# A change to a kernel

A Trainium2 kernel in Tile. Each change is traced through the code before it is run; then its result is given, and at the end why.

## The inputs

From the reference program:

~~~python
D_MODEL = 1024
BATCH = 1
SEQ = 256
DEPTH = 2
HEAD_DIM = 64
ROPE_THETA = 10000.0
SWA_HEADS = 16
SWA_KV_HEADS = 4
SWA_WINDOW = 128
SWA_BLOCK = 128
SWA_Q = SWA_HEADS * HEAD_DIM
SWA_KV = SWA_KV_HEADS * HEAD_DIM
SWA_IN = SWA_Q + 2 * SWA_KV
NSA_HEADS = 16
NSA_KV_HEADS = 4
CMP_LEN = 32
CMP_STRIDE = 16
CMP_HIDDEN = 256
SEL_BLOCK = 64
SEL_TOPN = 16
NSA_WINDOW = 512
NSA_QCHUNK = 32
SEL_FORCE = 1e4
NSA_Q = NSA_HEADS * HEAD_DIM
NSA_KV = NSA_KV_HEADS * HEAD_DIM
NSA_IN = NSA_Q + 6 * NSA_KV + 3 * NSA_HEADS
D_FF = 3584
N_EXPERTS = 8
TOP_K = 2
DN_ALPHA = (2 * DEPTH) ** 0.25
DN_BETA = (8 * DEPTH) ** -0.25
LN_EPS = 1e-5
NEG_INF = -1e30
N_EVEN = (DEPTH + 1) // 2
N_ODD = DEPTH // 2
kernel_name = 'hybrid_swa_sink_nsa_moe_deepnorm'
~~~

The reference program's inputs, by name, type and shape:

~~~text
x: float32 [1, 256, 1024]
a_w_in: float32 [1, 1024, 1536]
a_w_out: float32 [1, 1024, 1024]
a_sinks: float32 [1, 16]
b_w_in: float32 [1, 1024, 2608]
b_w_out: float32 [1, 1024, 1024]
b_cmp_pos_k: float32 [1, 32, 64]
b_cmp_pos_v: float32 [1, 32, 64]
b_cmp_k_w1: float32 [1, 2048, 256]
b_cmp_k_w2: float32 [1, 256, 64]
b_cmp_v_w1: float32 [1, 2048, 256]
b_cmp_v_w2: float32 [1, 256, 64]
ffn_w_gate: float32 [1, 1024, 3584]
ffn_w_up: float32 [1, 1024, 3584]
ffn_w_down: float32 [1, 3584, 1024]
moe_router: float32 [1, 1024, 8]
moe_w_gate: float32 [1, 8, 1024, 3584]
moe_w_up: float32 [1, 8, 1024, 3584]
moe_w_down: float32 [1, 8, 3584, 1024]
ln_gain: float32 [2, 2, 1024]
ln_bias: float32 [2, 2, 1024]
~~~

## The kernel

This version passes the check below. Parts that the changes do not touch are left out, as marked.

~~~python
from contextlib import ExitStack
import numpy as np
import concourse.bass as bass
import concourse.tile as tile
from concourse import mybir
from concourse._compat import with_exitstack
F32 = mybir.dt.float32
F32R = mybir.dt.float32r
BF16 = mybir.dt.bfloat16
I32 = mybir.dt.int32
AF = mybir.ActivationFunctionType
OP = mybir.AluOpType
AX = mybir.AxisListType
P = 128
S = 256
NT = S // P
D = 1024
KT = D // P
HD = 64
NH = 16
NKV = 4
G = NH // NKV
# ... lines 23 to 25 left out
NE = 8
CMP_LEN = 32
CMP_STRIDE = 16
NCMP = (S - CMP_LEN) // CMP_STRIDE + 1
CP = 16
CMP_HID = 256
SWA_IN = 1536
NSA_IN = 2608
SCALE = HD ** -0.5
ALPHA = 4 ** 0.25
# ... lines 36 to 43 stand in the diff
    inv = f32(1.0) / (f32(10000.0) ** (np.arange(0, HD, 2, dtype=f32) / f32(HD)))
# ... lines 45 to 57 stand in the diff
    c = np.arange(CP)[None, :]
    seen = ((CMP_STRIDE * c + CMP_LEN - 1 <= np.arange(S)[:, None]) & (c < NCMP)) * 1.0
    cmp_mask = np.stack([np.where(seen > 0, 0.0, NEG), seen], 1)
    fl = np.concatenate([eye, np.broadcast_to(j, (P, P)), np.broadcast_to(np.arange(NE)[None, :], (P, NE)),
                         np.full((P, 1), -0.5), (i // CP == np.arange(8)[None, :]) * 1.0], 1)
    return {"rope": rope.astype(f32), "cbf": bf.astype(bf16), "cf": fl.astype(f32),
            "cmask": cmp_mask.astype(f32)}
@with_exitstack
def trunk(ctx: ExitStack, tc: tile.TileContext, a, out, dbg=None):
    nc = tc.nc
    dbg = dbg or {}
    PE, ACT, DVE, POOL, SP = nc.tensor, nc.scalar, nc.vector, nc.gpsimd, nc.sync
    const = ctx.enter_context(tc.tile_pool(name="const", bufs=1))
    act = ctx.enter_context(tc.tile_pool(name="act", bufs=1))
    wts = ctx.enter_context(tc.tile_pool(name="wts", bufs=1))
# ... lines 73 to 127 stand in the diff
        PE.matmul(ps, xh, wl, start=False, stop=False)
        PE.matmul(ps, xl, wh, start=False, stop=last)
    def gemm(ps, T, part, k0, kt, cols=slice(None)):
        wh, wl = part
        for k in range(wh.shape[1]):
            mm3(ps, (T[0][:, k0 + k, :], T[1][:, k0 + k, :]), (wh[:, k, cols], wl[:, k, cols]),
                k0 + k == 0, k0 + k == kt - 1)
    def new_T():
        return tuple(act.tile([P, KT, P], F32R, name=n, tag=n, bufs=2) for n in ("Th", "Tl"))
    def transposed(src):
        T = new_T()
        for h in range(2):
            ps = bank().rearrange("p (k t) -> p k t", k=4)
            for k in range(4):
                PE.transpose(ps[:, k, :], src[:, (4 * h + k) * P:(4 * h + k + 1) * P], ident)
            split(T[0][:, 4 * h:4 * h + 4, :], T[1][:, 4 * h:4 * h + 4, :], ps)
        return T
    class Lazy(dict):
        def __init__(self, make):
            super().__init__()
            self.make = make
# ... lines 149 to 174 stand in the diff
            gens = [g for g in gens if next(g, gens) is not gens]
    def together_gen(*gens):
        gens = list(gens)
        while gens:
            gens = [g for g in gens if next(g, gens) is not gens]
            yield
    def run(*gens):
        for g in gens:
            yield from g
    class Norm:
        def __init__(self, xs, i, j):
            self.xs = xs
            self.at = i, j
            self.pre = [act.tile([P, D], F32, name="x", tag="x", bufs=4) for _ in range(NT)]
            self.st = [act.tile([P, 2, 6], F32, name="st", bufs=2) for _ in range(NT)]
        def load(self, gain, bias):
            i, j = self.at
            self.gain, self.bias = gain, bias
# ... lines 193 to 199 stand in the diff
            s = slice(h * 512, (h + 1) * 512)
            DVE.scalar_tensor_tensor(self.pre[t][:, s], self.xs[t][:, s], ALPHA, ps, op0=OP.mult, op1=OP.add)
            self.stats(t, h)
        def stats(self, t, h):
            DVE.bn_stats(self.st[t][:, h, :], self.pre[t][:, h * 512:(h + 1) * 512])
        def apply(self, t):
            mv = act.tile([P, 4], F32, name="mv", bufs=2)
            DVE.bn_aggr(mv[:, 0:2], self.st[t])
            DVE.tensor_scalar_add(mv[:, 2:3], mv[:, 1:2], EPS)
            POOL.tensor_tensor(mv[:, 3:4], mv[:, 2:3], mhalf, op=OP.pow)
            for h in range(2):
                s = slice(h * 512, (h + 1) * 512)
# ... lines 212 to 234 stand in the diff
        DVE.tensor_tensor(A, A, B, op=OP.add)
        return A
    def four_T(src):
        pb = bank().rearrange("p (k t) -> p k t", k=4)
# ... lines 239 to 251 stand in the diff
        k = rotate(pool, ps, t, NKV)
        kd = pool.tile([P, 2, NKV, 2, HD], F32R, name="kd", tag="p", bufs=PB)
# ... lines 254 to 273 stand in the diff
        def add(j):
# ... lines 275 to 281 stand in the diff
                    j == 0, j == KT - 1)
# ... lines 283 to 297 stand in the diff
    def plan_swiglu(w):
        back = None
        for wg, wu, wd in w:
            for c in range(NFC):
                f = slice(c * FC, (c + 1) * FC)
                plan(wg[:, f])
                plan(wu[:, f])
                if back is not None:
                    plan(back)
                back = wd[f, :]
# ... lines 308 to 316 left out
    plan(w1s[1], False)
    plan(wb[:, KW + 280:KW + 560])
    plan(w1s[2], False)
    plan(w1s[3], False)
    for c in (0, 512):
        plan(wb[:, c:c + 512])
    for h in range(2):
        plan(wo[:, h * 512:(h + 1) * 512])
# ... lines 325 to 330 stand in the diff
    SP.dma_start(nsink[:, 0, :], a["a_sinks"].to_broadcast([P, NH]))
    DVE.tensor_scalar_mul(nsink[:, 1, :], nsink[:, 0, :], -1.0)
    with tc.tile_pool(name="swa", bufs=1) as pool:
        PT, PB = 6, 6
        kT = pool.tile([P, 2, NKV, S], F32R, name="kT")
        v = pool.tile([P, NT, NKV, HD], F32, name="v")
        qT = [pool.tile([P, NH, P], F32R, name=f"qT{t}") for t in range(NT)]
        def keys_values(ps, t):
            ps = ps.rearrange("p (h d) -> p h d", d=HD)
            ts = slice(t * P, (t + 1) * P)
            ACT.activation(v[:, t], ps[:, NKV:, :], AF.Copy)
            yield from keys(pool, kT[:, 0, :, ts], kT[:, 1, :, ts], ps[:, :NKV, :], t)
# ... lines 343 to 350 stand in the diff
                      skip_group_check=True)
            for i in range(2):
# ... lines 353 to 366 stand in the diff
                DVE.tensor_scalar(p[:, i, :], p[:, i, :], mx[:, 5, i:i + 1], None, op0=OP.mult)
            yield
            pb = bank()[:, :2 * nk]
            for k in range(t + 1):
                for i in range(2):
# ... lines 372 to 378 stand in the diff
                for i in range(2):
                    n = 2 * k + i
                    PE.matmul(po[i * HD:(i + 1) * HD, :P], v[:, k, g, :], pt[:, n * P:(n + 1) * P],
# ... lines 382 to 396 stand in the diff
            if whole:
                parts = take(2)
                for t in range(n):
                    for i, part in enumerate(parts):
                        gemm(ps[t], Ts[t], part, i * KT // 2, KT)
            else:
                for i in range(2):
                    part, = take()
                    for t in range(n):
                        gemm(ps[t], Ts[t], part, i * KT // 2, KT)
        def down(c, hTs, ys, last, between=None):
            def add(t, i, part):
                for k in range(2):
                    for o in range(2):
                        mm3(ys[t][o], (hTs[t][0][:, 2 * i + k, :], hTs[t][1][:, 2 * i + k, :]),
                            (part[0][:, k, o * 512:(o + 1) * 512], part[1][:, k, o * 512:(o + 1) * 512]),
                            c == 0 and i + k == 0, c == NFC - 1 and i + k == 2)
            if last is None:
                for i in range(2):
                    part, = take()
                    for t in range(n):
                        add(t, i, part)
                    if i == 0 and between:
                        between()
            else:
                if between:
                    between()
                parts = take(2)
# ... lines 425 to 432 stand in the diff
            for c in range(NFC):
                gs = [bank() for _ in range(n)]
                gate_up(gs, Ts, c == 0)
                hs = []
                for t in range(n):
# ... lines 438 to 457 left out
                if ys is None:
                    ys = [[bank() for _ in range(2)] for _ in range(n)]
                follow(c)
                back = (lambda between=None, c=c, hTs=hTs, ys=ys, last=last:
                        down(c, hTs, ys, last if c == NFC - 1 else None, between))
# ... lines 463 to 481 stand in the diff
            ACT.dma_start(posn[:, k, :], a[pos][0].rearrange("(k s) d -> k (s d)", s=2))
        wk2 = pool.tile([P, 2, 2, HD], F32, name="wk2")
        wv2 = pool.tile([P, 2, HD], F32, name="wv2")
        for e in range(2):
            ACT.dma_start(wk2[:, :, e, :], a["b_cmp_k_w2"][0].rearrange("(k p) d -> p k d", p=P))
        ACT.dma_start(wv2, a["b_cmp_v_w2"][0].rearrange("(k p) d -> p k d", p=P))
        gate = pool.tile([P, NT, NH, 3], F32, name="gate")
        kT = pool.tile([P, 2, NKV, 2, S], F32R, name="kT")
        v = pool.tile([P, NT, 2, NKV, HD], F32, name="v")
        qT = [pool.tile([P, NH, P], F32R, name=f"qT{t}") for t in range(NT)]
        kcc = pool.tile([P, NKV, 2, CP], F32R, name="kcc")
        vcc = pool.tile([P, 2, 4, 2, HD], F32, name="vcc")
        cT = [pool.tile([P, NKV, S], F32, name="cT", tag="p", bufs=PB) for _ in range(2)]
        def blocks_in(ps, t):
            ps = ps.rearrange("p (h d) -> p h d", d=HD)
            ds = []
            for k in range(2):
                src = rotate(pool, ps[:, :NKV, :], t, NKV) if k == 0 else ps[:, NKV:, :]
                d = pool.tile([P, NKV, 2, HD], F32, name="d", tag="pt", bufs=PT)
                ACT.activation(d, twice(src), AF.Copy)
                ds.append(d)
            yield
            for k in range(2):
                (ACT.copy if k else DVE.tensor_copy)(cT[k][:, :, t * P:(t + 1) * P], four_T(ds[k]))
        def compress():
# ... lines 507 to 514 left out
                X = pool.tile([P, CMP_LEN // 2, NKV, CP], F32, name="X", tag="p", bufs=PB)
# ... lines 516 to 559 left out
            pb = bank().rearrange("p (u d) -> p u d", d=HD)
# ... lines 561 to 568 left out
        def selected(ps, t):
            ps = ps.rearrange("p (h d) -> p h d", d=HD)
            ts = slice(t * P, (t + 1) * P)
            ACT.activation(v[:, t, 0], ps[:, NKV:, :], AF.Copy)
            yield from keys(pool, kT[:, 0, :, 0, ts], kT[:, 1, :, 0, ts], ps[:, :NKV, :], t)
        def window(ps, t):
            ts = slice(t * P, (t + 1) * P)
            ACT.activation(v[:, t, 1].rearrange("p g d -> p (g d)")[:, :24], ps[:, 256:], AF.Copy)
            yield from keys(pool, kT[:, 0, :, 1, ts], kT[:, 1, :, 1, ts],
                            ps[:, :256].rearrange("p (h d) -> p h d", d=HD), t)
        def window_gates(ps, t):
            ACT.activation(v[:, t, 1].rearrange("p g d -> p (g d)")[:, 24:], ps[:, :232], AF.Copy)
            gt = gate[:, t].rearrange("p h b -> p (h b)")
            DVE.tensor_scalar_max(gt, ps[:, 232:], -80.0)
            ACT.activation(gt, gt, AF.Exp, scale=-1.0)
# ... lines 584 to 693 stand in the diff
    rt = moe.tile([P, KT, NE], F32, name="rt")
    rt2 = moe.tile([P, KT, 2, NE], F32R, name="rt2")
    ACT.dma_start(rt, a["moe_router"][0].rearrange("(k p) e -> p k e", p=P))
# ... lines 697 to 707 stand in the diff
        DVE.tensor_tensor(lg[:, t, :], ps[:, :NE], low, op=OP.add)
    def b8(x):
        return x.unsqueeze(2).to_broadcast([P, NT, NE])
    io = iota8.unsqueeze(1).to_broadcast([P, NT, NE])
    top = moe.tile([P, 2, NT], F32, name="top")
    hot = moe.tile([P, 2, NT, NE], F32, name="hot")
    tmp = moe.tile([P, NT, NE], F32, name="tmp")
# ... lines 715 to 718 left out
        DVE.scalar_tensor_tensor(tmp, tmp, 100.0, io, op0=OP.mult, op1=OP.add)
        DVE.tensor_reduce(idx, tmp, axis=AX.X, op=OP.min)
# ... lines 721 to 730 left out
    ps = bank()
    slot = moe.tile([P, NT, NE], F32, name="slot")
# ... lines 733 to 738 left out
    ps = bank()
# ... lines 740 to 742 left out
    count = moe.tile([P, 1], I32, name="count")
# ... lines 744 to 754 left out
    DVE.tensor_tensor(gates, gates, tmp, op=OP.add)
    norm = Norm(xs, 1, 1)
    acc = norm.pre
    for t in range(NT):
        ACT.activation(acc[t], xs[t], AF.Copy, scale=ALPHA)
    norm.load(*(act.tile([P, D], F32, name="x", tag="x", bufs=4) for _ in range(2)))
    class Expert:
        def __init__(self, slot_e, gate_e):
            self.slot, self.gate = slot_e, gate_e
        def gather(self):
# ... lines 765 to 776 left out
            ps = bank()
            for t in range(NT):
                PE.transpose(ps[:, t * P:(t + 1) * P], pick[:, t, :].bitcast(F32), ident)
            self.back = moe.tile([P, NT, P], F32R, name="back", bufs=2)
            ACT.activation(self.back, ps[:, :NT * P].rearrange("p (t q) -> p t q", t=NT), AF.Copy)
            ps = bank()
            for t in range(NT):
# ... lines 784 to 799 stand in the diff
    def job(e):
        def follow(c):
            if c == NFC - 2 and e + 1 < len(experts):
                experts[e + 1].gather()
        return Lazy(lambda t: experts[e].T), follow, experts[e].combine
    swiglu(moe, [job(e) for e in range(len(experts))], 1, 2)
    if dbg.get("over", True):
        over = nc.values_load(count[0:1, :], min_val=0, max_val=S)
        with tc.If(over > CAP):
            DVE.tensor_scalar_add(slot, slot, -float(CAP))
            with tc.For_i(0, NE, 1) as e:
                own_e = moe.tile([P, 2, NT, 1], F32, name="own_e")
                DVE.tensor_copy(own_e[:, 0], slot[:, :, bass.ds(e, 1)])
# ... lines 813 to 820 stand in the diff
    for t in range(NT):
        for h in range(2):
            norm.stats(t, h)
        norm.apply(t)
        SP.dma_start(out[0, t * P:(t + 1) * P, :], acc[t])
# ... lines 826 to 843 left out
~~~

## The check

Each version is built for the chip and then run in the instruction-level simulator with its race detector on. The run must end, and the outputs must be finite and agree with the reference within bounds. A version can fail by a data race, a semaphore race, a deadlock, NaN or inf, wrong values, a read of memory that it has not written, or a refusal by the build. The simulator fills memory that was never written with NaN and refuses most reads of bytes that still belong to an earlier tile. Tile gives a tile its slot at its first write; tiles of one tag take their slots in the order in which the code first writes them, while other ready work may be reordered; a deadlock over slots is found when the kernel is built. The race detector takes semaphore waits and drains, with what follows from them, as order. Queue order serves between TensorE's matmuls and transposes, except in the row-tile case below; on another engine it does not order a compute instruction's write after an earlier compute instruction's read, whatever the distance. It also counts as data races, when nothing orders them, two engines on one PSUM bank and 32-partition quadrant, reads included; two matmuls from different row tiles of one tiling mode into one bank and quadrant; and two Pool instructions in which different Q7 cores both read or both write the same 16 partitions, the cores being counted from each operand's start partition. A wait on an engine's compute instruction covers its earlier compute instructions. Most reads of SBUF or PSUM bytes last written under another tensor's name are refused, padding included.

## Change 1, to the kernel above

~~~diff
--- before.py
+++ after.py
@@ -36,8 +36,9 @@
 EPS = 1e-5
 NEG = -1e30
 CAP = 128
-RAW = 5
+RING = 10
 MORE = 4
+LAG = 3
 def constants():
     import ml_dtypes
     f32, bf16 = np.float32, ml_dtypes.bfloat16
@@ -45,13 +46,12 @@
     ang = np.arange(S, dtype=f32)[:, None] * inv[None, :].astype(f32)
     cos, sin = np.cos(ang).astype(f32), np.sin(ang).astype(f32)
     rope = np.stack([np.concatenate([cos, cos], 1), np.concatenate([-sin, sin], 1)], 1)
+    rope = np.concatenate([rope, rope * f32(SCALE)], 1)
     i, j = np.arange(P)[:, None], np.arange(P)[None, :]
     tri = np.where(j <= i, 0.0, NEG)
     upper = np.where(j > i, 0.0, NEG)
-    full = np.zeros((P, P))
     masks = np.stack([np.concatenate([tri] * 4, 1),
-                      np.concatenate([upper, tri] * 2, 1),
-                      np.concatenate([full, tri] * 2, 1)], 1)
+                      np.concatenate([upper, tri] * 2, 1)], 1)
     eye = np.eye(P)
     before = (i < j) * 1.0
     bf = np.concatenate([eye, before, np.ones((P, P)), masks.reshape(P, -1)], 1)
@@ -73,55 +73,64 @@
     psum = ctx.enter_context(tc.tile_pool(name="psum", bufs=8, space=bass.MemoryType.PSUM))
     def bank(dtype=F32):
         return psum.tile([P, 512], dtype, name="ps", tag="ps")
-    cbf = const.tile([P, 3 * P + 3 * 512], BF16, name="cbf")
+    cbf = const.tile([P, 3 * P + 2 * 512], BF16, name="cbf")
     cf = const.tile([P, 2 * P + NE + 9], F32, name="cf")
-    rope = const.tile([P, NT, 2, HD], F32, name="rope")
+    rope = const.tile([P, NT, 4, HD], F32, name="rope")
     cmask = const.tile([P, NT, 2, CP], F32, name="cmask")
     xs = [act.tile([P, D], F32, name="x", tag="x", bufs=4) for _ in range(NT)]
-    SP.dma_start(cf, a["cf"])
-    for t in range(NT):
-        SP.dma_start(xs[t], a["x"][0, t * P:(t + 1) * P, :])
+    SP.dma_start(cf[:, :P], a["cf"][:, :P])
+    SP.dma_start(xs[0], a["x"][0, :P, :])
     ident, iota, iota8, mhalf, own = (
         cf[:, :P], cf[:, P:2 * P], cf[:, 2 * P:2 * P + NE], cf[:, 2 * P + NE:2 * P + NE + 1], cf[:, 2 * P + NE + 1:])
     identb, before, ones = cbf[:, :P], cbf[:, P:2 * P], cbf[:, 2 * P:3 * P]
-    mask_tri, mask_band, mask_full = (cbf[:, 3 * P + 512 * k:3 * P + 512 * (k + 1)] for k in range(3))
+    mask_tri, mask_band = (cbf[:, 3 * P + 512 * k:3 * P + 512 * (k + 1)] for k in range(2))
     def split(hi, lo, src):
         ACT.activation(hi, src, AF.Copy)
         DVE.tensor_tensor(lo, src, hi.bitcast(F32), op=OP.subtract)
     PART = 2048
-    order, ready = [], []
-    state = {"fed": 0, "used": 0, "last": 0, "raws": 0, "more": None}
-    LIVE = 3
-    def new_raw():
-        state["raws"] += 1
+    order, raws, ready, taken = [], [], [], []
+    state = {"loaded": 0, "spare": 2, "ahead": 4, "more": None, "there": 0}
+    def slot8k():
         pool, n = state["more"] or (None, 0)
-        if state["raws"] % (RAW + n) < n:
-            return pool.tile([P, PART], F32, name="more", tag="more", bufs=n)
-        return wts.tile([P, PART], F32, name="raw", tag="raw", bufs=RAW)
-    def plan(src, exact=True):
+        if state["there"] < n:
+            state["there"] += 1
+            return pool.tile([P, PART], F32R, name="more", tag="more", bufs=n), True
+        return wts.tile([P, PART], F32R, name="w", tag="w", bufs=RING), False
+    def plan(src, exact=True, part=PART):
         kt, cols = src.shape[0] // P, src.shape[1]
-        n = max(i for i in range(1, PART // cols + 1) if kt % i == 0)
+        n = max(i for i in range(1, part // cols + 1) if kt % i == 0)
         for k0 in range(0, kt, n):
             order.append((src[k0 * P:(k0 + n) * P, :], n, cols, exact))
+    def load():
+        while state["loaded"] < len(order) and len(raws) < state["ahead"]:
+            src, n, cols, exact = order[state["loaded"]]
+            state["loaded"] += 1
+            slot, there = slot8k()
+            raw = slot.bitcast(F32)[:, :n * cols].rearrange("p (k f) -> p k f", k=n)
+            SP.dma_start(raw, src.rearrange("(k p) f -> p k f", p=P))
+            raws.append((raw, exact, there))
     def feed():
-        src, n, cols, exact = order[state["fed"]]
-        state["fed"] += 1
-        raw = new_raw()[:, :n * cols]
-        SP.dma_start(raw.rearrange("p (k f) -> p k f", k=n), src.rearrange("(k p) f -> p k f", p=P))
+        load()
+        raw, exact, there = raws.pop(0)
         if not exact:
-            ready.append((raw.rearrange("p (k f) -> p k f", k=n),))
+            ready.append(((raw,), there))
             return
-        hi, lo = (wts.tile([P, PART], F32R, name=x, tag=x, bufs=LIVE)[:, :n * cols] for x in ("hi", "lo"))
+        n, cols = raw.shape[1:]
+        (hi, a_), (lo, b_) = slot8k(), slot8k()
+        hi, lo = (x[:, :n * cols].rearrange("p (k f) -> p k f", k=n) for x in (hi, lo))
         split(hi, lo, raw)
-        ready.append(tuple(v.rearrange("p (k f) -> p k f", k=n) for v in (hi, lo)))
-    def take(count=1):
-        state["used"] += state["last"]
-        state["last"] = count
-        while state["fed"] < min(len(order), max(state["used"] + LIVE, state["used"] + count)):
+        state["there"] -= there
+        ready.append(((hi, lo), a_ + b_))
+        load()
+    def take(count=1, spare=None):
+        for _, there in taken:
+            state["there"] -= there
+        spare = state["spare"] if spare is None else spare
+        while (raws or state["loaded"] < len(order)) and len(ready) < count + spare:
             feed()
-        parts = ready[:count]
+        taken[:] = ready[:count]
         del ready[:count]
-        return parts
+        return [part for part, _ in taken]
     def mm3(ps, lhs, w, first, last):
         (xh, xl), (wh, wl) = lhs, w
         PE.matmul(ps, xh, wh, start=first, stop=False)
@@ -149,26 +158,34 @@
         def __missing__(self, t):
             self[t] = self.make(t)
             return self[t]
-    def project(Ts, width, outs, whole=False):
+    def project(Ts, width, outs, whole=0):
         outs.update({t: bank()[:, :width] for t in range(NT)})
+        k0 = 0
         if whole:
-            parts = take(2)
+            Ts[0]
+            parts = take(whole)
             for t in range(NT):
                 for i, part in enumerate(parts):
-                    gemm(outs[t], Ts[t], part, i * KT // 2, KT)
+                    gemm(outs[t], Ts[t], part, i * KT // whole, KT)
                     yield
-        else:
-            for i in range(2):
-                part, = take()
-                for t in range(NT):
-                    gemm(outs[t], Ts[t], part, i * KT // 2, KT)
-                    yield
+        while not whole and k0 < KT:
+            part, = take()
+            for t in range(NT):
+                gemm(outs[t], Ts[t], part, k0, KT)
+                yield
+            k0 += part[0].shape[1]
+    def one(g):
+        next(g, None)
+        yield
+    def after(n, g):
+        for _ in range(n):
+            yield
+        yield from g
     def weave(main, *side):
-        side = list(side)
         for _ in main:
             for g in side:
                 next(g, None)
-        together(*side)
+        return side
     def together(*gens):
         gens = list(gens)
         while gens:
@@ -193,7 +210,7 @@
             for dst, src in ((gain, a["ln_gain"]), (bias, a["ln_bias"])):
                 ACT.dma_start(dst, src[i, j:j + 1, :].to_broadcast([P, D]))
         def load_raw(self):
-            gb = new_raw()
+            gb = wts.tile([P, PART], F32, name="gb", tag="gb", bufs=1)
             self.load(gb[:, :D], gb[:, D:])
             return self
         def add(self, t, h, ps):
@@ -212,23 +229,27 @@
                 v = self.pre[t][:, s]
                 DVE.scalar_tensor_tensor(v, v, mv[:, 0:1], self.gain[:, s], op0=OP.subtract, op1=OP.mult)
                 DVE.scalar_tensor_tensor(v, v, mv[:, 3:4], self.bias[:, s], op0=OP.mult, op1=OP.add)
-    def out_half(oTs, norm):
+        def close(self, t, Ts):
+            if t == 1:
+                Ts[0]
+            self.apply(t)
+    def out_half(oTs, norm, Ts):
         ps = [bank() for _ in range(NT)]
-        parts = take(2)
+        parts = take(2, 1)
         for t in range(NT):
             for i, part in enumerate(parts):
                 gemm(ps[t], oTs[t], part, i * KT // 2, KT)
             norm.add(t, 1, ps[t])
-            norm.apply(t)
+            norm.close(t, Ts)
     def keep(name, xs):
         if name in dbg:
             for t in range(NT):
                 SP.dma_start(dbg[name][t * P:(t + 1) * P, :], xs[t])
-    def rotate(pool, ps, t, n):
+    def rotate(pool, ps, t, n, scaled=0):
         A, B = (pool.tile([P, 8, HD], F32, name="rot", tag="pt", bufs=PT)[:, :n, :] for _ in range(2))
         H = HD // 2
         def tab(k, lo, hi):
-            return rope[:, t, k, lo:hi].unsqueeze(1).to_broadcast([P, n, hi - lo])
+            return rope[:, t, 2 * scaled + k, lo:hi].unsqueeze(1).to_broadcast([P, n, hi - lo])
         DVE.tensor_tensor(A, ps, tab(0, 0, HD), op=OP.mult)
         DVE.tensor_tensor(B[:, :, :H], ps[:, :, H:], tab(1, 0, H), op=OP.mult)
         DVE.tensor_tensor(B[:, :, H:], ps[:, :, :H], tab(1, H, HD), op=OP.mult)
@@ -239,13 +260,14 @@
         for g in range(4):
             PE.transpose(pb[:, g, :], src[:, g].rearrange("p a d -> p (a d)"), ident)
         return pb
-    def queries(pool, dst, ps, t):
-        q = rotate(pool, ps.rearrange("p (h d) -> p h d", d=HD), t, 8)
+    def queries(pool, dst, ps, t, gap=1):
+        q = rotate(pool, ps.rearrange("p (h d) -> p h d", d=HD), t, 8, 1)
         qs = pool.tile([P, 8, 2, HD], F32R, name="qs", tag="p", bufs=PB)
         split(qs[:, :, 0, :], qs[:, :, 1, :], q)
-        yield
-        ACT.activation(dst[:, 0:4, :], four_T(qs[:, 0:4].bitcast(F32)), AF.Copy)
-        DVE.tensor_copy(dst[:, 4:8, :], four_T(qs[:, 4:8].bitcast(F32)))
+        for _ in range(gap):
+            yield
+        for h in (0, 4):
+            ACT.activation(dst[:, h:h + 4, :], four_T(qs[:, h:h + 4].bitcast(F32)), AF.Copy)
     def twice(k):
         return k.unsqueeze(2).to_broadcast([P, NKV, 2, HD])
     def keys(pool, hi, lo, ps, t):
@@ -254,20 +276,16 @@
         split(kd[:, 0], kd[:, 1], twice(k))
         yield
         ACT.activation(hi, four_T(kd[:, 0].bitcast(F32)), AF.Copy)
-        DVE.tensor_copy(lo, four_T(kd[:, 1].bitcast(F32)))
+        ACT.activation(lo, four_T(kd[:, 1].bitcast(F32)), AF.Copy)
     def attention(units, done):
         units = list(units)
         n = len(units)
-        for i in range(n + 2):
-            if i < n:
-                next(units[i])
-            if 0 <= i - 1 < n:
-                next(units[i - 1])
-            if 0 <= i - 2 < n:
-                next(units[i - 2], None)
-                done(i - 2)
-            if i < n:
-                next(units[i])
+        for i in range(n + LAG + 1):
+            for back in (1, LAG, 0, LAG + 1):
+                if 0 <= i - back < n:
+                    next(units[i - back], None)
+                    if back == LAG + 1:
+                        done(i - back)
             yield
     def out_first(oTs, norm):
         ps, cur = [], []
@@ -275,7 +293,7 @@
             if j == 0:
                 ps.extend(bank() for _ in range(NT))
             if j % 4 == 0:
-                cur[:] = take()
+                cur[:] = take(1, 1 + j // 4)
             wh, wl = cur[0]
             for t in range(NT):
                 mm3(ps[t], (oTs[t][0][:, j, :], oTs[t][1][:, j, :]), (wh[:, j % 4, :], wl[:, j % 4, :]),
@@ -283,15 +301,20 @@
                 if j == KT - 1:
                     norm.add(t, 0, ps[t])
         return add
-    def pairs(unit, oTs, norm):
+    def pairs(units, oTs, norm):
         add = out_first(oTs, norm)
+        every, ends = [], {}
+        for j in range(KT):
+            every += units(j)
+            ends[len(every) - 1] = j
         def done(i):
-            if i % NT == 0 and i >= NT:
-                add(i // NT - 1)
-        yield from attention((unit(t, j) for j in range(KT) for t in range(NT)), done)
+            if ends.get(i, 0) > 0:
+                add(ends[i] - 1)
+        yield from attention(every, done)
         add(KT - 1)
     wa, wo = a["a_w_in"][0], a["a_w_out"][0]
-    for c in (1024, 0, 512):
+    plan(wa[:, 1024:1536], part=PART // 2)
+    for c in (0, 512):
         plan(wa[:, c:c + 512])
     for h in range(2):
         plan(wo[:, h * 512:(h + 1) * 512])
@@ -325,6 +348,12 @@
     plan_swiglu([(a["moe_w_gate"][0, e], a["moe_w_up"][0, e], a["moe_w_down"][0, e])
                  for e in range(dbg.get("experts", NE))])
     Ts = Lazy(lambda t: transposed(xs[t]))
+    state["ahead"] = 2
+    load()
+    SP.dma_start(xs[1], a["x"][0, P:, :])
+    state["ahead"] = 4
+    load()
+    SP.dma_start(cf[:, P:], a["cf"][:, P:])
     SP.dma_start(cbf, a["cbf"])
     SP.dma_start(rope, a["rope"].rearrange("(t p) k d -> p t k d", p=P))
     nsink = const.tile([P, 2, NH], F32, name="nsink")
@@ -343,8 +372,8 @@
         def unit(t, j):
             g, nk = j // 2, (t + 1) * P
             hs = slice(2 * j, 2 * j + 2)
-            mx = pool.tile([P, 6, 2], F32, name="mx", bufs=4)
-            p = pool.tile([P, 2, S], F32, name="p", tag="p2", bufs=4)[:, :, :nk]
+            mx = pool.tile([P, 6, 2], F32, name="mx", bufs=6)
+            p = pool.tile([P, 2, S], F32, name="p", tag="p2", bufs=5)[:, :, :nk]
             ps = bank()[:, :2 * nk]
             s = ps.rearrange("p (h k) -> p h k", h=2)
             PE.matmul(ps, identb, (mask_band if t else mask_tri)[:, :2 * nk], start=True, stop=False,
@@ -353,14 +382,13 @@
                 for part in range(2):
                     PE.matmul(s[:, i, :], qT[t][:, 2 * j + i, :], kT[:, part, g, :nk], start=False,
                               stop=i == 1 and part == 1, skip_group_check=True)
-            DVE.tensor_reduce(mx[:, 0, :], s, axis=AX.X, op=OP.max)
-            DVE.scalar_tensor_tensor(mx[:, 1, :], mx[:, 0, :], -SCALE, nsink[:, 1, hs], op0=OP.mult, op1=OP.min)
+            DVE.tensor_reduce(mx[:, 0, :], s, axis=AX.X, op=OP.max, negate=True)
+            DVE.tensor_tensor(mx[:, 1, :], mx[:, 0, :], nsink[:, 1, hs], op=OP.min)
+            for i in range(2):
+                ACT.activation(p[:, i, :], s[:, i, :], AF.Exp, bias=mx[:, 1, i:i + 1], accum_out=mx[:, 4, i:i + 1])
+            yield
             DVE.tensor_tensor(mx[:, 2, :], mx[:, 1, :], nsink[:, 0, hs], op=OP.add)
-            for i in range(2):
-                ACT.activation(p[:, i, :], s[:, i, :], AF.Exp, bias=mx[:, 1, i:i + 1], scale=SCALE,
-                               accum_out=mx[:, 4, i:i + 1])
             ACT.activation(mx[:, 3, :], mx[:, 2, :], AF.Exp)
-            yield
             DVE.tensor_tensor(mx[:, 5, :], mx[:, 3, :], mx[:, 4, :], op=OP.add)
             DVE.reciprocal(mx[:, 5, :], mx[:, 5, :])
             for i in range(2):
@@ -372,7 +400,7 @@
                     n = 2 * k + i
                     PE.transpose(pb[:, n * P:(n + 1) * P], p[:, i, k * P:(k + 1) * P], ident)
             pt = pool.tile([P, 2 * S], F32, name="pt", tag="pt", bufs=PT)[:, :2 * nk]
-            (ACT.copy if j % 2 else DVE.tensor_copy)(pt, pb)
+            ACT.activation(pt, pb, AF.Copy)
             yield
             po = bank()
             for k in range(t + 1):
@@ -382,15 +410,19 @@
                               start=k == 0, stop=k == t, skip_group_check=True)
             split(oTs[t][0][:, j, :], oTs[t][1][:, j, :], po[:, :P])
         ps_kv, ps_q = {}, [{}, {}]
-        for _ in project(Ts, 512, ps_kv, True):
+        for _ in project(Ts, 512, ps_kv, 4):
             pass
-        weave(project(Ts, 512, ps_q[0]), run(*(keys_values(ps_kv[t], t) for t in range(NT))))
-        weave(project(Ts, 512, ps_q[1]), run(*(queries(pool, qT[t][:, 0:8, :], ps_q[0][t], t) for t in range(NT))))
-        oTs = [new_T() for t in range(NT)]
+        together(*weave(project(Ts, 512, ps_q[0]), run(*(keys_values(ps_kv[t], t) for t in range(NT)))))
+        oTs = Lazy(lambda t: new_T())
         norm = Norm(xs, 0, 0).load_raw()
-        together(run(*(queries(pool, qT[t][:, 8:16, :], ps_q[1][t], t) for t in range(NT))), pairs(unit, oTs, norm))
-    out_half(oTs, norm)
-    xs = norm.pre
+        att = pairs(lambda j: [unit(0, j), unit(1, j)], oTs, norm)
+        rest = weave(project(Ts, 512, ps_q[1]),
+                     run(*(queries(pool, qT[t][:, 0:8, :], ps_q[0][t], t) for t in range(NT))), after(2, att))
+        together(*rest, *(after(t, queries(pool, qT[t][:, 8:16, :], ps_q[1][t], t, 3)) for t in range(NT)))
+    x1 = norm.pre
+    Ts = Lazy(lambda t: transposed(x1[t]))
+    out_half(oTs, norm, Ts)
+    xs = x1
     keep("x1", xs)
     def swiglu(pool, jobs, n, hbufs):
         def gate_up(ps, Ts, whole):
@@ -425,8 +457,7 @@
                 for t in range(n):
                     for i, part in enumerate(parts):
                         add(t, i, part)
-                    for o in range(2):
-                        last(t, o, ys[t][o])
+                    last(t, ys[t])
         back = None
         for job, (Ts, follow, last) in enumerate(jobs):
             ys = None
@@ -463,19 +494,18 @@
         back()
     with tc.tile_pool(name="ffn", bufs=1) as pool:
         norm = Norm(xs, 0, 1).load_raw()
-        def add_ffn(t, o, ps):
-            norm.add(t, o, ps)
-            if o == 1:
-                norm.apply(t)
-        x1 = xs
-        swiglu(pool, [(Lazy(lambda t: transposed(x1[t])), lambda c: None, add_ffn)], NT, 2 * NT)
-    xs = norm.pre
+        x2 = norm.pre
+        Tb = Lazy(lambda t: transposed(x2[t]))
+        def add_ffn(t, ys):
+            for o in range(2):
+                norm.add(t, o, ys[o])
+            norm.close(t, Tb)
+        swiglu(pool, [(Ts, lambda c: None, add_ffn)], NT, 2 * NT)
+    xs, Ts = norm.pre, Tb
     keep("x2", xs)
     SP.dma_start(cmask, a["cmask"].rearrange("(t p) k c -> p t k c", p=P))
-    x2 = xs
-    Ts = Lazy(lambda t: transposed(x2[t]))
     with tc.tile_pool(name="nsa", bufs=1) as pool:
-        PT, PB = 6, 4
+        PT, PB = 8, 4
         posT = pool.tile([P, 2, CMP_LEN // 2], F32, name="posT")
         posn = pool.tile([CMP_LEN // 2, 2, P], F32, name="posn")
         for k, pos in enumerate(("b_cmp_pos_k", "b_cmp_pos_v")):
@@ -584,110 +614,111 @@
             DVE.tensor_scalar_add(gt, gt, 1.0)
             DVE.reciprocal(gt, gt)
             yield
-        pcTs = Lazy(lambda t: pool.tile([P, 2, P], F32, name=f"pcT{t}"))
-        def compressed(t, u):
+        pcT = pool.tile([P, NT, 2, P], F32, name="pcT")
+        def compressed(u):
             hs = slice(8 * u, 8 * u + 8)
-            ps = bank()[:, :256].rearrange("p (h a c) -> p h a c", h=8, c=CP)
-            for i in range(8):
-                PE.matmul(ps[:, i].rearrange("p a c -> p (a c)"), qT[t][:, 8 * u + i, :],
-                          kcc[:, 2 * u + i // G].rearrange("p a c -> p (a c)"), start=True, stop=True)
-            pc = pool.tile([P, 8, CP], F32, name="pc", bufs=2)
-            sm = pool.tile([P, 3, 8], F32, name="sm", bufs=2)
+            ps = bank().rearrange("p (t h a c) -> p t h a c", t=NT, h=8, c=CP)
+            for t in range(NT):
+                for i in range(8):
+                    PE.matmul(ps[:, t, i].rearrange("p a c -> p (a c)"), qT[t][:, 8 * u + i, :],
+                              kcc[:, 2 * u + i // G].rearrange("p a c -> p (a c)"), start=True, stop=True)
+            pc = pool.tile([P, NT, 8, CP], F32, name="pc", bufs=1)
+            sm = pool.tile([P, 3, NT, 8], F32, name="sm", bufs=1)
             def over(k):
-                return cmask[:, t, k, :].unsqueeze(1).to_broadcast([P, 8, CP])
+                return cmask[:, :, k, :].unsqueeze(2).to_broadcast([P, NT, 8, CP])
             def per_head(x):
-                return x.unsqueeze(2).to_broadcast([P, 8, CP])
-            DVE.tensor_tensor(pc, ps[:, :, 0, :], over(0), op=OP.add)
-            DVE.tensor_tensor(pc, pc, ps[:, :, 1, :], op=OP.add)
-            DVE.tensor_reduce(sm[:, 0, :], pc, axis=AX.X, op=OP.max)
-            DVE.tensor_tensor(pc, pc, per_head(sm[:, 0, :]), op=OP.subtract)
-            ACT.activation(pc, pc, AF.Exp, scale=SCALE)
+                return x.unsqueeze(3).to_broadcast([P, NT, 8, CP])
+            DVE.tensor_tensor(pc, ps[:, :, :, 0, :], over(0), op=OP.add)
+            DVE.tensor_tensor(pc, pc, ps[:, :, :, 1, :], op=OP.add)
+            DVE.tensor_reduce(sm[:, 0], pc, axis=AX.X, op=OP.max)
+            DVE.tensor_tensor(pc, pc, per_head(sm[:, 0]), op=OP.subtract)
+            ACT.activation(pc, pc, AF.Exp)
             yield
             DVE.tensor_tensor(pc, pc, over(1), op=OP.mult)
-            DVE.tensor_reduce(sm[:, 1, :], pc, axis=AX.X, op=OP.add)
-            DVE.tensor_scalar_max(sm[:, 1, :], sm[:, 1, :], 1e-30)
-            DVE.reciprocal(sm[:, 1, :], sm[:, 1, :])
-            DVE.tensor_tensor(sm[:, 2, :], sm[:, 1, :], gate[:, t, hs, 0], op=OP.mult)
-            DVE.tensor_tensor(pc, pc, per_head(sm[:, 2, :]), op=OP.mult)
-            yield
-            pb = bank()[:, :P]
-            PE.transpose(pb, pc.rearrange("p h c -> p (h c)"), ident)
-            DVE.tensor_copy(pcTs[t][:, u, :], pb)
-        def unit(t, j):
-            g, nk = j // 2, (t + 1) * P
-            per = 2 if t == 0 else 1
-            mx = pool.tile([P, 4, 2, 2], F32, name="mx", bufs=4)
-            p = pool.tile([P, 2, 2, S], F32, name="p", tag="p", bufs=PB)[:, :, :, :nk]
-            views = []
-            for b in range(2 // per):
-                ps = bank()
-                s = ps.rearrange("p (h b k) -> p h b k", h=per, b=2)
-                diagonal = ps.rearrange("p (n k) -> p n k", k=nk)[:, :, t * P:]
-                mask = [diagonal, identb, mask_tri[:, :2 * per * P].rearrange("p (n k) -> p n k", k=P)]
-                if t == 0:
-                    PE.matmul(*mask, start=True, stop=False, skip_group_check=True)
-                for i in range(per):
-                    for part in range(2):
-                        PE.matmul(s[:, i], qT[t][:, 2 * j + per * b + i, :], kT[:, part, g, :, :nk],
-                                  start=t > 0 and part == 0, stop=t == 0 and i + part == per, skip_group_check=True)
-                if t > 0:
-                    PE.matmul(*mask, start=False, stop=True, skip_group_check=True)
-                hs = slice(per * b, per * (b + 1))
-                DVE.tensor_reduce(mx[:, 0, hs, :], s, axis=AX.X, op=OP.max)
-                DVE.tensor_scalar_mul(mx[:, 1, hs, :], mx[:, 0, hs, :], -SCALE)
-                for i in range(per):
-                    k = per * b + i
-                    for br in range(2):
-                        ACT.activation(p[:, k, br, :], s[:, i, br, :], AF.Exp, bias=mx[:, 1, k, br:br + 1],
-                                       scale=SCALE, accum_out=mx[:, 2, k, br:br + 1])
-            yield
-            DVE.reciprocal(mx[:, 3], mx[:, 2])
-            DVE.tensor_tensor(mx[:, 3], mx[:, 3], gate[:, t, 2 * j:2 * j + 2, 1:3], op=OP.mult)
-            for i in range(2):
+            DVE.tensor_reduce(sm[:, 1], pc, axis=AX.X, op=OP.add)
+            DVE.tensor_scalar_max(sm[:, 1], sm[:, 1], 1e-30)
+            DVE.reciprocal(sm[:, 1], sm[:, 1])
+            DVE.tensor_tensor(sm[:, 2], sm[:, 1], gate[:, :, hs, 0], op=OP.mult)
+            DVE.tensor_tensor(pc, pc, per_head(sm[:, 2]), op=OP.mult)
+            yield
+            yield
+            pb = bank()[:, :NT * P].rearrange("p (t q) -> p t q", t=NT)
+            for t in range(NT):
+                PE.transpose(pb[:, t, :], pc[:, t].rearrange("p h c -> p (h c)"), ident)
+            ACT.activation(pcT[:, :, u, :], pb, AF.Copy)
+        sums = {}
+        def unit(t, j, heads):
+            g, nk, n = j // 2, (t + 1) * P, len(heads)
+            hs = slice(2 * j + heads[0], 2 * j + heads[0] + n)
+            mx = pool.tile([P, 3, 2, 2], F32, name="mx", bufs=6)[:, :, :n, :]
+            p = pool.tile([P, 512], F32, name="p", tag="pt", bufs=PT).rearrange("p (h b k) -> p h b k", h=n, b=2)
+            ps = bank()
+            s = ps.rearrange("p (h b k) -> p h b k", h=n, b=2)
+            diagonal = ps.rearrange("p (n k) -> p n k", k=nk)[:, :, t * P:]
+            mask = [diagonal, identb, mask_tri[:, :2 * n * P].rearrange("p (n k) -> p n k", k=P)]
+            if t == 0:
+                PE.matmul(*mask, start=True, stop=False, skip_group_check=True)
+            for i, h in enumerate(heads):
+                for part in range(2):
+                    PE.matmul(s[:, i], qT[t][:, 2 * j + h, :], kT[:, part, g, :, :nk],
+                              start=t > 0 and part == 0, stop=t == 0 and i + part == n, skip_group_check=True)
+            if t > 0:
+                PE.matmul(*mask, start=False, stop=True, skip_group_check=True)
+            DVE.tensor_reduce(mx[:, 0], s, axis=AX.X, op=OP.max, negate=True)
+            for i in range(n):
                 for br in range(2):
-                    DVE.tensor_scalar(p[:, i, br, :], p[:, i, br, :], mx[:, 3, i, br:br + 1], None, op0=OP.mult)
-            yield
-            pts = []
-            for k in range(t + 1):
-                pb = bank().rearrange("p (b i q) -> p b i q", b=2, i=2)
+                    ACT.activation(p[:, i, br, :], s[:, i, br, :], AF.Exp, bias=mx[:, 0, i, br:br + 1],
+                                   accum_out=mx[:, 1, i, br:br + 1])
+            yield
+            DVE.reciprocal(mx[:, 2], mx[:, 1])
+            DVE.tensor_tensor(mx[:, 2], mx[:, 2], gate[:, t, hs, 1:3], op=OP.mult)
+            for i in range(n):
                 for br in range(2):
-                    for i in range(2):
-                        PE.transpose(pb[:, br, i, :], p[:, i, br, k * P:(k + 1) * P], ident)
-                pt = pool.tile([P, 2, 2, P], F32, name="pt", tag="pt", bufs=PT)
-                (ACT.copy if k else DVE.tensor_copy)(pt, pb)
-                pts.append(pt)
-            yield
-            po = bank()[:, :P]
-            PE.matmul(po, vcc[:, j // 4, j % 4].rearrange("p e d -> p (e d)"), pcTs[t][:, j // 4, :], start=True,
-                      stop=False, skip_group_check=True)
-            for k in range(t + 1):
-                for br in range(2):
-                    for i in range(2):
-                        PE.matmul(po[i * HD:(i + 1) * HD, :], v[:, k, br, g, :], pts[k][:, br, i, :], start=False,
-                                  stop=k == t and br == 1, skip_group_check=True)
-            split(oTs[t][0][:, j, :], oTs[t][1][:, j, :], po)
+                    DVE.tensor_scalar(p[:, i, br, :], p[:, i, br, :], mx[:, 2, i, br:br + 1], None, op0=OP.mult)
+            yield
+            steps = [(i, br, k) for k in range(t + 1) for br in range(2) for i in range(n)]
+            pb = bank()
+            for m, (i, br, k) in enumerate(steps):
+                PE.transpose(pb[:, m * P:(m + 1) * P], p[:, i, br, k * P:(k + 1) * P], ident)
+            pt = pool.tile([P, 512], F32, name="pt", tag="pt", bufs=PT)
+            ACT.activation(pt, pb, AF.Copy)
+            yield
+            if heads[0] == 0:
+                sums[t, j] = bank()[:, :P]
+            po = sums[t, j]
+            for m, (i, br, k) in enumerate(steps):
+                h = heads[i]
+                PE.matmul(po[h * HD:(h + 1) * HD, :], v[:, k, br, g, :], pt[:, m * P:(m + 1) * P],
+                          start=k + br == 0, stop=False, skip_group_check=True)
+            if heads[-1] == 1:
+                PE.matmul(po, vcc[:, j // 4, j % 4].rearrange("p e d -> p (e d)"), pcT[:, t, j // 4, :], start=False,
+                          stop=True, skip_group_check=True)
+                split(oTs[t][0][:, j, :], oTs[t][1][:, j, :], po)
         ps = [{} for _ in range(6)]
-        for _ in project(Ts, 512, ps[0], True):
+        for _ in project(Ts, 512, ps[0], 2):
             pass
-        weave(project(Ts, 512, ps[1]), run(*(blocks_in(ps[0][t], t) for t in range(NT))))
         comp = compress()
-        weave(project(Ts, 280, ps[2]), run(*(selected(ps[1][t], t) for t in range(NT))))
+        together(*weave(project(Ts, 512, ps[1]), run(*(blocks_in(ps[0][t], t) for t in range(NT)), one(comp))))
+        together(*weave(project(Ts, 280, ps[2]), run(one(comp), *(selected(ps[1][t], t) for t in range(NT)))))
         next(comp)
+        together(*weave(project(Ts, 280, ps[3]), run(*(window(ps[2][t], t) for t in range(NT)))))
         next(comp)
-        next(comp)
-        weave(project(Ts, 280, ps[3]), run(*(window(ps[2][t], t) for t in range(NT))))
-        next(comp)
-        weave(project(Ts, 512, ps[4]), comp, run(*(window_gates(ps[3][t], t) for t in range(NT))))
-        weave(project(Ts, 512, ps[5]), run(*(queries(pool, qT[t][:, 0:8, :], ps[4][t], t) for t in range(NT)),
-                                           together_gen(*(compressed(t, 0) for t in range(NT)))))
-        oTs = [new_T() for t in range(NT)]
+        together(*weave(project(Ts, 512, ps[4]), run(one(comp), *(window_gates(ps[3][t], t) for t in range(NT)), one(comp))))
+        state.update(spare=1, ahead=5)
+        oTs = Lazy(lambda t: new_T())
         norm = Norm(xs, 1, 0).load_raw()
-        together(run(*(queries(pool, qT[t][:, 8:16, :], ps[5][t], t) for t in range(NT)),
-                     together_gen(*(compressed(t, 1) for t in range(NT)))), pairs(unit, oTs, norm))
+        att = pairs(lambda j: [unit(0, j, (0, 1)), unit(1, j, (0,)), unit(1, j, (1,))], oTs, norm)
+        rest = weave(project(Ts, 512, ps[5]),
+                     run(one(comp), *(queries(pool, qT[t][:, 0:8, :], ps[4][t], t) for t in range(NT))), after(2, att))
+        together(*rest, compressed(0),
+                 *(after(t, queries(pool, qT[t][:, 8:16, :], ps[5][t], t, 3)) for t in range(NT)),
+                 after(7, compressed(1)))
     moe = ctx.enter_context(tc.tile_pool(name="moe", bufs=1))
-    state["more"] = (moe, MORE)
-    out_half(oTs, norm)
-    xs = norm.pre
+    state.update(more=(moe, MORE), spare=2, ahead=RING + MORE - 6)
+    x3 = norm.pre
+    Ts = Lazy(lambda t: transposed(x3[t]))
+    out_half(oTs, norm, Ts)
+    xs = x3
     keep("x3", xs)
     if dbg.get("stop") == "x3":
         return
@@ -697,11 +728,10 @@
     split(rt2[:, :, 0, :], rt2[:, :, 1, :], rt)
     lg = moe.tile([P, NT, NE], F32, name="lg")
     for t in range(NT):
-        T = transposed(xs[t])
         ps = bank()
         for k in range(KT):
             for part in range(2):
-                PE.matmul(ps[:, :2 * NE], T[part][:, k, :], rt2[:, k].rearrange("p a e -> p (a e)"),
+                PE.matmul(ps[:, :2 * NE], Ts[t][part][:, k, :], rt2[:, k].rearrange("p a e -> p (a e)"),
                           start=k + part == 0, stop=k + part == KT)
         low = moe.tile([P, NE], F32, name="low", bufs=2)
         DVE.tensor_copy(low, ps[:, NE:2 * NE])
@@ -784,16 +814,20 @@
                 PE.matmul(ps[:, :1], pick[:, t, :].bitcast(F32), self.gate(t), start=t == 0, stop=t == NT - 1)
             self.share = moe.tile([P, 1], F32, name="share", bufs=2)
             DVE.tensor_copy(self.share, ps[:, :1])
-        def combine(self, _, o, y):
-            s = slice(o * 512, (o + 1) * 512)
-            yh, yl = (moe.tile([P, 512], F32R, name=x, tag=x, bufs=2) for x in ("yh", "yl"))
-            ACT.activation(yh, y, AF.Identity, scale=self.share)
-            DVE.scalar_tensor_tensor(yl, y, self.share, yh.bitcast(F32), op0=OP.mult, op1=OP.subtract)
-            for t in range(NT):
-                ps = bank()
-                PE.matmul(ps, self.back[:, t, :], yh, start=True, stop=False)
-                PE.matmul(ps, self.back[:, t, :], yl, start=False, stop=True)
-                DVE.tensor_tensor(acc[t][:, s], acc[t][:, s], ps, op=OP.add)
+        def combine(self, _, ys):
+            parts = []
+            for y in ys:
+                yh, yl = (moe.tile([P, 512], F32R, name=x, tag=x, bufs=2) for x in ("yh", "yl"))
+                ACT.activation(yh, y, AF.Identity, scale=self.share)
+                DVE.scalar_tensor_tensor(yl, y, self.share, yh.bitcast(F32), op0=OP.mult, op1=OP.subtract)
+                parts.append((yh, yl))
+            for o, (yh, yl) in enumerate(parts):
+                s = slice(o * 512, (o + 1) * 512)
+                for t in range(NT):
+                    ps = bank()
+                    PE.matmul(ps, self.back[:, t, :], yh, start=True, stop=False)
+                    PE.matmul(ps, self.back[:, t, :], yl, start=False, stop=True)
+                    DVE.tensor_tensor(acc[t][:, s], acc[t][:, s], ps, op=OP.add)
     experts = [Expert(lambda t, e=e: slot[:, t, e:e + 1], lambda t, e=e: gates[:, t, e:e + 1])
                for e in range(dbg.get("experts", NE))]
     experts[0].gather()
@@ -813,8 +847,8 @@
                 DVE.tensor_copy(own_e[:, 1], gates[:, :, bass.ds(e, 1)])
                 x = Expert(lambda t: own_e[:, 0, t, :], lambda t: own_e[:, 1, t, :])
                 x.gather()
-                del order[:], ready[:]
-                state.update(fed=0, used=0, last=0)
+                del order[:], raws[:], ready[:], taken[:]
+                state.update(loaded=0, there=0)
                 plan_swiglu([tuple(a[w][0, bass.ds(e, 1)].rearrange("a r c -> (a r) c")
                                    for w in ("moe_w_gate", "moe_w_up", "moe_w_down"))])
                 swiglu(moe, [(Lazy(lambda t: x.T), lambda c: None, x.combine)], 1, 2)
~~~

### Trace

1. The diff, hunk by hunk:
- Constants: `RING = 10`, `LAG = 3`; `rope` gets a copy scaled by `SCALE` (4 rows); `mask_full` goes.
- `cbf` is `[P, 3*P + 2*512]`, `rope` `[P, NT, 4, HD]`; `cf` and `x` loads are cut up and reordered.
- Weights: one SBUF tag `w` (10 slots of 8 KiB) replaces `raw`, `hi`, `lo`; new `load`, `feed`, `take`, `slot8k`.
- `project`, `one`, `after`, `weave` (returns its sides undrained).
- `gb` tag; `Norm.close`; `out_half` with `Ts`; `rotate` with `scaled`; `queries` with `gap`; four copies move from DVE to ACT.
- `attention` becomes a four-stage pipeline; `pairs` takes unit lists.
- SWA unit: negated reduce, no scale, two `mx` halves; `oTs` lazy.
- `swiglu`: `last(t, ys[t])`; `Ts` shared between layers.
- NSA: one `pcT` tile, `compressed(u)` over both `t`, units split by heads, `sums`, new weaving.
- MoE: router reads `Ts`; `combine` takes both halves; the loop resets the new lists.

2. Constants. `cbf` is read at `3 * P + 512 * k` for k = 0, 1, so the last column is 3*128 + 1024 = 1408, the tile's width. `tab` reads `2 * scaled + k`, at most 3 of 4. Queries carry `SCALE` through the rope table, and both attentions drop `scale=SCALE`; `compressed` drops it too. `negate=True` gives minus the maximum, which is the bias the exponent wants. The factor appears once everywhere.

3. Start-up loads. `ident` is `cf[:, :P]`, loaded first; `mhalf`, `iota8` and `own` lie in `cf[:, P:]`, loaded before any printed reader. `xs[1]` is loaded before `Ts[1]` is made, because `Ts` is lazy and its first use is in `project`.

4. Weight ring. Could `take(4)` starve on 10 slots? With spare 2 it feeds until 6 parts are ready, so it wants 12 high/low slots. After three feeds, 6 high/low and 4 raw slots are held, and the fourth pair needs part 0 released. Part 0 is read by `gemm` for t = 0 and t = 1. Neither depends on part 3: the banks differ, `Ts[1]` only needs `xs[1]`, and ready work may pass the waiting split. Part 0 can be released, the fourth pair gets its slots, and the chain moves. No cycle follows from the printed lines.

5. SWA order. `project` with 512 columns of q has two parts and two t, so 4 yields. The run side does q0's first stage, then q0's end with q1's first stage, then q1's end. `after(2, att)` reaches attention step 0 on main trip 3, after qT[0] and qT[1] heads 0 to 7 are written. Heads 8 to 15 come from `queries` with gap 3, the later at round 5 of `together`; unit j = 4 has index 8 and starts at attention step 8, which is round 7. Those writes precede their reads.

6. `attention`. At step i, with `for back in (1, LAG, 0, LAG + 1)`, a unit started at step i gets its second `next` at i+1, its third at i+3 and its fourth at i+4. The NSA unit has three yields, so its last part, with `po`, runs at i+4. Unit 0 therefore finishes at step 4.

7. PSUM of the NSA `po`. For t = 0, `start=k + br == 0` is set on the first matmul of partitions 0-63 and of 64-127. The Trainium skill's PSUM page says a first matmul clears bits only in the quadrants that it writes, so the halves do not disturb each other. Both then have their columns' bits set, and the 128-partition `vcc` matmul with `start=False` adds. For t = 1 the bank is kept in `sums` between two units, and the second unit starts only its own half. The accumulation is sound if its operands exist.

8. Who writes `pcT` before `po` reads it? The only writer printed is `ACT.activation(pcT[:, :, u, :], pb, AF.Copy)` in `compressed(u)`; the reader is `PE.matmul(po, vcc[...], pcT[:, t, j // 4, :], ...)`. In `compressed` there is a yield after `ACT.activation(pc, pc, AF.Exp)`, then two in a row after the last multiply. The write happens on the fourth `next`.

9. The NSA schedule by hand. `weave(project(Ts, 512, ps[5]), run(one(comp), ...), after(2, att))` has 4 trips:
- trip 1: `comp`; `after` idles.
- trip 2: q0 first stage; `after` idles.
- trip 3: q0 ends, q1 first stage; attention step 0 (unit 0: t = 0, j = 0, heads 0 and 1).
- trip 4: q1 ends; attention step 1.

The run side is now exhausted. `together(*rest, compressed(0), ...)` then goes in list order:
- round 1: attention step 2; `compressed(0)` first `next` (scores, exponent).
- round 2: attention step 3 (unit 0 transposes into `pt`); second `next` (normalise).
- round 3: attention step 4, unit 0's last part; afterwards `compressed(0)`'s third `next`, which passes only the empty stage.
- round 4: attention step 5; then the fourth `next`, which writes `pcT[:, :, 0, :]`.

10. Does unit 0 really touch `pcT` at step 4? Its heads are `(0, 1)`, so `heads[-1] == 1` holds, and it issues the matmul on `pcT[:, 0, 0, :]`. That is round 3; the first write is traced in round 4. Dependencies come from traced order, so the read has no producer and the later write is merely a write after a read. `pcT = pool.tile(...)` does not fill the tile, and no other printed line does. The matmul reads bytes that nothing wrote under this name.

11. The other reads of that tile. Unit 2 (t = 1, head 1) ends at step 6, round 5, after the write. `after(7, compressed(1))` writes in round 11; unit 12, the first with j = 4, ends at step 16, round 15. Only the first unit is early.

12. Remaining places. `combine` allocates two `yh` and two `yl` with `bufs=2`, both read before the next expert's pair. The router's `Ts[t]` were made from `x3` after `apply` of the same t: `close(1)` makes `Ts[0]` after `apply(0)`. The loop's reset sets `there=0` and clears `taken`. Nothing here precedes step 10's read.

13. Weighing. Step 4's slot chain can be met in some order; step 10 is fixed by the generators' counts and occurs on every schedule. The forecast is a read of `pcT` before its first write. NaN reaching the output would be its consequence if the read itself were not refused.

Verdict before the run: it reads memory that it has not written, or goes out of bounds (chance of passing: 5 in 100).

### Result

The version read memory that it had not written, or went out of bounds.

~~~text
RuntimeError: Attempt to read data for sbuf tensor pcT_2672 (id: 338) accessed memory that's potentially conflicting with
  - kd_276 (line 275, id: 51)
~~~

## Trying a fix

Step 10 found it: `pcT_2672` (id 338) is the tile read too early, and `kd_276` (line 275, id 51) the earlier tile on those bytes. The repair must trace `compressed(0)`'s write before attention step 4; one stage fewer and first place do so without moving attention.

~~~diff
--- before.py
+++ after.py
@@ -642,5 +642,4 @@
             DVE.tensor_tensor(pc, pc, per_head(sm[:, 2]), op=OP.mult)
             yield
-            yield
             pb = bank()[:, :NT * P].rearrange("p (t q) -> p t q", t=NT)
             for t in range(NT):
@@ -711,5 +710,5 @@
         rest = weave(project(Ts, 512, ps[5]),
                      run(one(comp), *(queries(pool, qT[t][:, 0:8, :], ps[4][t], t) for t in range(NT))), after(2, att))
-        together(*rest, compressed(0),
+        together(compressed(0), *rest,
                  *(after(t, queries(pool, qT[t][:, 8:16, :], ps[5][t], t, 3)) for t in range(NT)),
                  after(7, compressed(1)))
~~~

`compressed(0)` now writes `pcT[:, :, 0, :]` on its third `next`, in round 3 and ahead of attention step 4 there. `compressed(1)` writes in round 10, before unit 12 ends in round 15. All its query operands are ready by trip 4. The bank and the `pc` slot it needs are held briefly, and the earlier build met no slot deadlock. What remains is a fault that the stopped run hid, in the later attention or the MoE part. Chance of passing: 83 in 100.

The patched version passed the check.

The run confirms that both edits together pass; neither was tested alone, and the patched version was not run on a chip. By the count both are needed: the dropped yield alone leaves the write behind attention in round 3, the reordering alone leaves it in round 4. It cures the fault: the write is now traced first, so the read waits for it. The try's "All its query operands are ready by trip 4" holds for `compressed(0)` only: those of `compressed(1)` are written in rounds 4 and 5, before its first `next` in round 8. The patch gives up the empty stage, for `compressed(1)` too. The printed code shows no other place to mend.

## Why change 1 failed

The rule, from the check's text: most reads of SBUF or PSUM bytes last written under another tensor's name are refused. The message does not name the reading instruction; by the trace's count it is the first unit's `vcc` matmul, the one read of `pcT` traced before its write.

Before change 1, `weave` drained `compressed(t, 0)` before `pairs` began.

A chip would be harmed: the code puts the read first, so stale bytes enter the compressed branch of the first unit (not run).

The trace in hindsight. Steps 9 and 10 decided it, and recounted, both hold, as does step 11.

Step 1 is false in "four copies move from DVE to ACT": the diff changes five places, in `queries`, `keys`, the SWA `pt`, `pcT` and the NSA `pt`.

Step 4's open doubt, a slot cycle on ten `w` slots, is settled: the first failure came in the simulator, so that build found no deadlock, and the patched version passed. Step 8 rested on printed lines; those left out are unchanged by the diff, which is what introduces this `pcT` tile, so they hold no writer of it.

Step 13 is false in its forecast of NaN if the read were not refused: the message names the bytes of `kd_276`, which `split` had written, so the matmul would have met stale values there and not the NaN fill.

To carry over. When generators are re-woven so that a consumer starts before its producer has drained, count the `next` calls from both sides to the first write and the first read of each shared tile, including the order within one round.
